# A change to a kernel

A Trainium2 kernel in raw Bass. Each change is traced through the code before it is run; then its result is given, and at the end why.

## The inputs

From the reference program:

~~~python
D_MODEL = 2048
BATCH = 1
SEQ = 256
DEPTH = 1
DEC_BATCH = 8
DEC_SEQ = 1
PAST_LEN = 2048
PAGE_SIZE = 128
HEAD_DIM = 128
N_HEADS = D_MODEL // HEAD_DIM
N_HEADS_SB = N_HEADS // 4
N_HEADS_MEM = 4
N_HEADS_DIL = N_HEADS - N_HEADS_SB - N_HEADS_MEM
W_DIL = N_HEADS_DIL * HEAD_DIM
W_SB = N_HEADS_SB * HEAD_DIM
W_MEM = N_HEADS_MEM * HEAD_DIM
PROJ_W = 3 * W_DIL + 3 * W_SB + W_MEM
DIL_PATTERNS = ((128, 1), (512, 4), (2048, 16))
WIN_MAX = max(w for w, _ in DIL_PATTERNS)
N_MEM = 256
D_FF = ((8 * D_MODEL // 3 + 255) // 256) * 256
ROPE_THETA = 10000.0
RMS_EPS = 1e-6
HALF_STEP = 0.5
Q_BLOCK = 128
ATTN_SCALE = HEAD_DIM ** -0.5
SB_BIAS_INIT = -6.0
POOL_NUM, POOL_DEN = 5, 4
kernel_name = 'hymba_dilated_stickbreak_memory_decoder_step'
~~~

The reference program's inputs, by name, type and shape:

~~~text
x_prompt: float32 [1, 256, 2048]
x_sample: float32 [8, 1, 2048]
mem_prompt: float32 [1, 256, 2048]
cache_win_k: float32 [1, 8, 2048, 8, 128]
cache_win_v: float32 [1, 8, 2048, 8, 128]
cache_sb_k: float32 [1, 160, 128, 4, 128]
cache_sb_v: float32 [1, 160, 128, 4, 128]
cache_mem_k: float32 [1, 8, 256, 4, 128]
cache_mem_v: float32 [1, 8, 256, 4, 128]
page_table: int32 [8, 16]
g_ffn1_pre: float32 [1, 2048]
w_ffn1_gu: float32 [1, 2048, 11264]
w_ffn1_down: float32 [1, 5632, 2048]
g_ffn1_post: float32 [1, 2048]
g_mix_pre: float32 [1, 2048]
w_in: float32 [1, 2048, 5120]
sb_bias: float32 [1, 4]
g_mem: float32 [1, 2048]
w_mem_kv: float32 [1, 2048, 1024]
g_out_a: float32 [1, 1024]
g_out_b: float32 [1, 512]
g_out_m: float32 [1, 512]
w_out: float32 [1, 2048, 2048]
g_mix_post: float32 [1, 2048]
g_ffn2_pre: float32 [1, 2048]
w_ffn2_gu: float32 [1, 2048, 11264]
w_ffn2_down: float32 [1, 5632, 2048]
g_ffn2_post: float32 [1, 2048]
~~~

## The kernel

This version passes the check below. Parts that the changes do not touch are left out, as marked.

~~~python
from contextlib import ExitStack
import numpy as np
import concourse.bass as bass
from concourse import mybir
F32 = mybir.dt.float32
F32R = mybir.dt.float32r
I32 = mybir.dt.int32
ACT = mybir.ActivationFunctionType
ALU = mybir.AluOpType
AX = mybir.AxisListType
P = 128
D_MODEL = 2048
SEQ = 256
DEC = 8
TOK = SEQ + DEC
KT = D_MODEL // P
D_FF = 5632
FF_STEPS = D_FF // 512
PAST = 2048
PAGE = 128
PAGES = PAST // PAGE
HD = 128
H_WIN, H_SB, H_MEM = 8, 4, 4
HEADS = H_WIN + H_SB + H_MEM
W_WIN, W_SB, W_MEM = H_WIN * HD, H_SB * HD, H_MEM * HD
N_MEM = 256
SCALE = HD ** -0.5
# ... lines 28 to 38 left out
G_MEM, G_PRE1, G_POST1, G_PREM, G_OUT, G_POSTM, G_PRE2, G_POST2 = range(0, 128, 16)
IN_GROUPS = [6, 7, 0, 1, 9, 2, 3, 4, 5, 8]
Q_GROUPS = {0: H_WIN, 2: 0, 3: 4, 4: H_WIN + H_SB}
KV_GROUPS = {1: 8, 5: 0, 6: 4, 7: 12, 8: 16, 9: 20}
# ... lines 43 to 45 left out
WIN_PARTS = [(1920, 1, 128), (0, 16, 96), (1536, 4, 96)]
TILES_B = PAGES // 2 + 3 + 1
# ... lines 48 to 54 stand in the diff
        return divmod(t, PAGES // 2)
# ... lines 56 to 70 stand in the diff
    first, last = TILES * i // (HEADS + 1), TILES * (i + 1) // (HEADS + 1)
    at = (first, first + 2, first + 4, last)
    return range(at[part], at[part + 1])
def decoder_step(nc, x_prompt, x_sample, mem_prompt, win_k, win_v, sb_k, sb_v, mem_k, mem_v, page_table,
                 gains, w_gu, w_down, w_in, sb_bias, w_mem_kv, w_out, consts, outs):
    (y_prompt, y_sample, nwk_p, nwv_p, nsk_p, nsv_p, nmk_p, nmv_p, nwk_s, nwv_s, nsk_s, nsv_s) = outs
    with ExitStack() as ctx:
        def sb(name, shape, dt=F32, where=ctx):
            return where.enter_context(nc.sbuf_tensor(name, shape, dt))
        def sem(name):
            return ctx.enter_context(nc.semaphore(name))
        raw = sb("raw", [P, RAW_SLOTS, 4, 512])
        wh = sb("wh", [P, UNIT_SLOTS, 2, 512], F32R)
        wl = sb("wl", [P, UNIT_SLOTS, 2, 512], F32R)
        with ExitStack() as part:
# ... lines 86 to 91 stand in the diff
        G = sb("G", [P, P])
        ident = sb("ident", [P, P])
        ones = sb("ones", [P, P])
# ... lines 95 to 97 left out
        win_count = sb("win_count", [P, 2, SEQ])
        sb_mask = sb("sb_mask", [P, 2, SEQ])
        part_count = sb("part_count", [P, 3])
        pick = sb("pick", [P, 4, DEC * 4])
        chosen = sb("chosen", [P, DEC])
        eps = sb("eps", [P, 2])
        r_out = sb("r_out", [P, TOK])
        bias = sb("bias", [P, H_SB])
        pages = sb("pages", [1, DEC * PAGES], I32)
        root = sb("root", [P, TOK])
        r_pre = sb("r_pre", [P, TOK])
        r_post = sb("r_post", [P, TOK])
        with ExitStack() as part:
            late_rows = sb("late_rows", [P, 2, 512], F32, part)
        sq = sb("sq", [P, 2, TOK])
        acc = sb("acc", [P, 3, TOK])
        with ExitStack() as part:
# ... lines 115 to 125 stand in the diff
        with ExitStack() as part:
            qT = sb("qT", [P, HEADS, TOK], F32, part)
        y = sb("y", [P, KT, TOK])
# ... lines 129 to 162 left out
        mem_sum = sb("mem_sum", [P, 2])
        mem_r = sb("mem_r", [P, 2])
        ps = [ctx.enter_context(nc.psum_tensor(f"ps{i}", [P, 512], F32)) for i in range(8)]
# ... lines 166 to 168 left out
        first_loaded, const_loaded, rows_loaded, mem_loaded = sem("first_loaded"), sem("const_loaded"), sem("rows_loaded"), sem("mem_loaded")
# ... lines 170 to 172 left out
        NORMS = ["ffn1", "post1", "mix", "out_a", "out_b", "out_m", "postm", "ffn2", "post2"]
        PREPS = ["mem", "ffn1", "mix", "out", "ffn2"]
        squared = {s: sem(f"squared_{s}") for s in NORMS}
# ... lines 176 to 182 stand in the diff
        g_read, silu_done, gate_ready, u_read, hh_made, hl_made, y_added = (
            [sem(f"{n}{l}") for l in range(2)]
            for n in ("g_read", "silu_done", "gate_ready", "u_read", "hh_made", "hl_made", "y_added"))
# ... lines 186 to 197 left out
        v_loaded = [sem(f"v_loaded{i}") for i in range(V_SLOTS)]
        x_parked, x_back, sample_sq = (sem(n) for n in ("x_parked", "x_back", "sample_sq"))
        UPDATES = ["mix", "ffn2", "end"]
        y_scaled = {s: sem(f"y_scaled_{s}") for s in UPDATES}
        sq_made = {s: sem(f"sq_made_{s}") for s in ("post1", "mix", "postm", "ffn2", "post2")}
        pages_summed = sem("pages_summed")
        k_used = sem("k_used")
        v_weighed, sum_taken, sum_picked = sem("v_weighed"), sem("sum_taken"), sem("sum_picked")
# ... lines 206 to 211 left out
        mem_stored, y_stored = sem("mem_stored"), sem("y_stored")
        rows_stored = [sem(f"rows_stored{i}") for i in range(4)]
        sample_out = sem("sample_out")
# ... lines 215 to 221 stand in the diff
        def unit_of(chunk):
            return 2 * chunk
        def raw_unit(c):
            chunk, n = divmod(c, 2)
            beside = CH_IN <= chunk < CH_IN + 8 or CH_OUT <= chunk < CH_OUT + 8
            return raw[:, chunk % RAW_SLOTS, n:4:2] if beside else raw[:, chunk % RAW_SLOTS, 2 * n:2 * n + 2]
# ... lines 228 to 233 stand in the diff
            return 4 * g + j if g < 2 else (4 * (g - 2) + j) % 6
        def is_sb(h):
            return H_WIN <= h < H_WIN + H_SB
        def per_head(ap, n):
            return ap.rearrange("p (b h) -> p b h", h=n)
        def halves(ap):
# ... lines 240 to 254 stand in the diff
            def load_const(tile, src):
                sp.dma_start(tile, src).then_inc(const_loaded, 16)
            def load_chunk(n, slot, src, first=False):
                if not first:
                    sp.wait_ge(lo_made, 2 * n - 6)
                sp.dma_start(raw[:, slot], src).then_inc(w_loaded[slot], 16)
            def load_pair(n, c, weights, cols, first=False):
                if not first:
                    sp.wait_ge(lo_made, 2 * n - 6)
                src = weights.rearrange("(k p) (g n) -> p g k n", p=P, n=512)[:, cols, 2 * c:2 * c + 2]
                sp.dma_start(raw[:, n % RAW_SLOTS].rearrange("p (g k) n -> p g k n", g=2), src
                             ).then_inc(w_loaded[n % RAW_SLOTS], 16)
            def load_neighbours(n, c, weights, col):
                sp.wait_ge(lo_made, 2 * n - 6)
                src = weights.rearrange("(k p) n -> p k n", p=P)[:, 2 * c:2 * c + 2, 512 * col:512 * col + 1024]
                sp.dma_start(raw[:, n % RAW_SLOTS].rearrange("p (k g) n -> p k (g n)", g=2), src
                             ).then_inc(w_loaded[n % RAW_SLOTS], 16)
            for tile, src in ((gain_rows, gains), (ident, consts["ident"]), (ones, consts["ones"])):
                sp.dma_start(tile[:], src).then_inc(first_loaded, 16)
            for t in range(2):
                sp.dma_start(x_rows[:, t], x_prompt[0, P * t:P * t + P]).then_inc(rows_loaded, 16)
            sp.dma_start(xs_rows[:], x_sample[:, 0]).then_inc(rows_loaded, 16)
# ... lines 277 to 279 left out
            for t in range(2):
                sp.dma_start(mem_space[:].rearrange("p k (t n) -> p k t n", t=2)[:, :, t],
                             mem_prompt[0, P * t:P * t + P].rearrange("p (k n) -> p k n", k=KT)
                             ).then_inc(mem_loaded, 16)
            load_const(tri[:], consts["tri"])
            load_const(cosT[:], consts["cos"])
            load_const(sinT[:], consts["sin"])
            load_const(win_count[:], consts["win_count"])
            load_const(sb_mask[:], consts["sb_mask"])
            load_const(part_count[:], consts["part_count"])
            load_const(pick[:], consts["pick"])
            load_const(bias[:], sb_bias.to_broadcast([P, H_SB]))
            load_const(pages[:], page_table.rearrange("b p -> (b p)").rearrange("(a n) -> a n", a=1))
            def ffn(l, base):
                wgu = w_gu[l][0].rearrange("(k p) n -> p k n", p=P)
                wdn = w_down[l][0].rearrange("(k p) n -> p k n", p=P)
                def gate_up(i, n):
                    for half in range(2):
                        for c in range(4):
                            load_chunk(n + 4 * half + c, c,
# ... lines 300 to 317 left out
            def load_in(n):
# ... lines 319 to 325 left out
                if n < 40:
                    src, col = win_, IN_GROUPS[g]
                else:
                    src, col = wout, g - 10
                load_chunk(CH_IN + n, c, src[:, 4 * c:4 * c + 4, 512 * col:512 * col + 512])
            def load_tile(b, k, dst, done, pool, window, memory):
                if k < PAGES // 2:
                    for j in range(2):
                        page = sp.value_load(pages[0:1, bass.ds(b * PAGES + (2 * k + j), 1)])
                        sp.dma_start(dst[:, 512 * j:512 * j + 512],
                                     pool[0][bass.ds(page, 1)].rearrange("a p h d -> p (a h d)")
                                     ).then_inc(done, 16)
                elif k < TILES_B - 1:
                    at, step, n = WIN_PARTS[k - PAGES // 2]
                    src = window[0][bass.ds(b, 1)][:, at:at + step * (n - 1) + 1:step]
                    sp.dma_start(dst[0:n], src.rearrange("a p h d -> p (a h d)")).then_inc(done, 32)
                else:
                    src = memory[0][bass.ds(b, 1)].rearrange("a (t p) h d -> p (a t) (h d)", p=P)
                    sp.dma_start(dst.rearrange("p (t n) -> p t n", t=2), src).then_inc(done, 32)
            def load_keys(t):
                b, k = key_tile(t)
                if t >= K_SLOTS:
                    sp.wait_ge(k_used, t - K_SLOTS + 1)
                load_tile(b, k, key_slot(t), k_loaded[t % K_SLOTS], sb_k, win_k, mem_k)
            for n in range(10):
                load_in(n)
            sp.wait_ge(const_loaded, 16 * 9)
            sp.wait_ge(xl_ready["mem"], KT)
            for t in range(2):
                load_keys(t)
            sp.wait_ge(squared["mix"], KT)
            sp.wait_ge(xl_ready["mix"], KT)
            sp.dma_start(x_park, xT[:].rearrange("p k t -> p (k t)")).then_inc(x_parked, 16)
            for n in range(10, 12):
                load_in(n)
            sp.wait_ge(x_parked, 16)
# ... lines 362 to 368 left out
                t += 2
            for t in range(t, TILES):
# ... lines 371 to 394 stand in the diff
                pe.wait_ge(lo_made, v + 1)
                for j in range(4):
                    if first and guard is not None:
                        guard(j)
                    out = ps[bank[j] if isinstance(bank, list) else bank + j][:, 0:width]
                    for kk in range(2):
# ... lines 401 to 404 left out
                        mm = pe.matmul(out, w_lo, rh(k0 + kk), start=False, stop=last and kk == 1)
                    if last and j < 3:
                        mm.then_inc(done, 1)
                mm.then_inc(unit_used, 1)
# ... lines 409 to 424 left out
            def sum_beside(name):
                pe.wait_ge(squared[name], KT)
                pe.matmul(ps[0][:, TOK:512], ones[:], acc[:, 0, 0:512 - TOK], start=True, stop=True,
                          skip_group_check=True)
                pe.matmul(ps[1][:, TOK:2 * TOK + TOK - 512], ones[:], acc[:, 0, 512 - TOK:TOK], start=True, stop=True,
                          skip_group_check=True).then_inc(summed, 1)
            def sum_partitions(name, bank, a=0, width=TOK):
                pe.wait_ge(squared[name], {"out_a": H_WIN, "out_b": H_SB, "out_m": H_MEM}.get(name, KT))
                pe.matmul(ps[bank][:, 0:width], ones[:], acc[:, a, 0:width], start=True, stop=True
                          ).then_inc(summed, 1)
# ... lines 435 to 446 left out
            def turn_memory(part):
                pe.wait_ge(mem_scaled, 2)
                pe.wait_ge(g_read[0], 4 * (part + 2) + 4)
                for k in range(4 * part, 4 * part + 4):
                    for t in range(2):
                        mm = pe.transpose(ps[k % 4][:, P * t:P * t + P], mem_space[:, k, P * t:P * t + P], ident[:])
                    mm.then_inc(mem_turned, 1)
            def ffn(l, base, name, guard_g, guard_u, bank_free):
# ... lines 455 to 467 left out
                def down(i, par, v, end=False):
                    def guard(q, j):
                        if q >= 2:
                            pe.wait_ge(y_added[l], i * 16 + (16 + 4 * (q - 2) + j + 1))
                        elif end:
                            pe.wait_ge(y_added[l], i * 16 + (8 + 4 * q + j + 1))
# ... lines 474 to 484 left out
                for pair in range(0, (FF_STEPS - 1) // 2):
                    i = pair * 2 + 1
                    for a in range(2):
                        v = i * 24 + (u0 - 8 + 24 * a)
# ... lines 489 to 497 stand in the diff
            ffn(0, CH_FFN1, "ffn1", lambda j: None, lambda j: None, lambda: pe.wait_ge(turn_read, KT))
            u_mem = unit_of(CH_MEM)
            def value_unit(c):
                v, slot = u_mem + 2 * c + 1, (2 * c + 1) % UNIT_SLOTS
                pe.wait_ge(lo_made, v + 1)
                for t in range(2):
                    if c == 0:
                        pe.wait_ge(y_added[0], 16 * FF_STEPS + 12 + t + 1)
                    out = ps[4 + t][:]
                    for kk in range(2):
# ... lines 508 to 511 left out
                        mm = pe.matmul(out, x_lo, wh[:, slot, kk], start=False, stop=c == 7 and kk == 1)
                    if c == 7 and t == 0:
                        mm.then_inc(memv_done, 1)
                mm.then_inc(unit_used, 1)
            for c in range(8):
# ... lines 517 to 519 left out
                unit(u_mem + 2 * c, (2 * c) % UNIT_SLOTS, lambda k: xh[:, k, 0:N_MEM], lambda k: xl[:, k, 0:N_MEM],
                     2 * c, 0, N_MEM, c == 0, c == 7, memk_done,
                     lambda j: pe.wait_ge(y_added[0], 16 * FF_STEPS + 8 + j + 1))
                value_unit(c)
            def turn_memory_keys():
                pe.wait_ge(rooted, nth("post1"))
                pe.wait_ge(memk_read, 4)
                for t in range(2):
                    for h in range(H_MEM):
                        mm = pe.transpose(ps[6 + t][:, P * h:P * h + P], memkT[:, h, P * t:P * t + P], ident[:])
# ... lines 530 to 598 left out
            def score(i):
# ... lines 600 to 607 left out
                else:
                    keys = kv[:, h, 0:SEQ] if h < H_WIN else memkT[:, h - H_WIN - H_SB]
                    for t in range(2):
                        mm = pe.matmul(ps[bank][:, SEQ * t:SEQ * t + SEQ], qT[:, h, P * t:P * t + P], keys,
                                       start=True, stop=True)
                mm.then_inc(scored, 1)
            def turn(i):
# ... lines 615 to 618 left out
                if H_WIN <= h < H_WIN + H_SB:
# ... lines 620 to 622 left out
                    mm = pe.matmul(out[:, SEQ:512], tri[:], spent[:, SEQ:512], start=True, stop=True)
                else:
                    for kt in range(2):
                        for qt in range(2):
                            mm = pe.transpose(ps[bank][:, SEQ * kt + P * qt:SEQ * kt + P * qt + P],
                                              sm[:, i % 2, qt, P * kt:P * kt + P], ident[:])
                mm.then_inc(c_made, 1)
            def weigh(i):
# ... lines 631 to 634 left out
                for kt in range(2):
# ... lines 636 to 640 left out
                    mm = pe.matmul(ps[4][:, 0:SEQ], val, pT[:, i % 2, kt], start=kt == 0, stop=kt == 1)
                mm.then_inc(o_done, 1)
            pe.wait_ge(kv_rows_made, 18)
            score(0)
            score(1)
            def weigh_values(t):
# ... lines 647 to 656 stand in the diff
                    elif k < MEM_TILE:
                        pe.wait_ge(p_ready, 3)
                        c = k - PAGES // 2
                        q, first, last = j, c == 0, c == 2
                        by = zw[0:n, 2 * c + j].rearrange("p b h -> p (b h)")
# ... lines 662 to 668 stand in the diff
                for h in range(HEADS):
                    kind = 0 if is_sb(h) else 1 + h // 4 if h < H_WIN else 3
                    at = HD * (h % 4)
                    mm = pe.matmul(ps[7][:, DEC * h:DEC * h + DEC], sums[:, 0 if is_sb(h) else 1, at:at + HD],
                                   pick[:, kind, h % 4:4 * DEC:4], start=True, stop=True)
                mm.then_inc(sum_picked, 1)
# ... lines 675 to 698 left out
            two_groups(u_out, TOK, (4, 0), (out_done, out_done),
                       (lambda j: wait_one(j, o_read, HEADS), lambda j: wait_one(j, rooted, nth("out_m"))),
                       xl_ready["out"], lambda: None)
            for g in range(2, 4):
                group(u_out + 8 * g, TOK, 4 * ((g + 1) % 2), out_done,
                      lambda j: pe.wait_ge(out_read, 4 * (g - 2) + j + 1))
# ... lines 705 to 724 stand in the diff
                if isinstance(i, int):
                    c, i = i * per + c, 0
# ... lines 727 to 735 left out
            def upper(name, k, ready, n, gain):
                act.wait_ge(ready, n)
                src = qT if name == "out" else mem_space if name == "mem" else xT
                width = N_MEM if name == "mem" else TOK
                scale = 1.0 if gain is None else G[:, gain + k:gain + k + 1]
                act.activation(xh[:, k, 0:width], src[:, k, 0:width], ACT.Copy, scale=scale
                               ).then_inc(xh_ready[name], 1)
            def take_root(name, bank, size, before, half=False, width=TOK):
                act.wait_ge(summed, nth(name))
                if before is not None:
                    act.wait_ge(r_ready, nth(before))
                f = 4.0 if half else 1.0
                act.activation(root[:, 0:width], ps[bank][:, 0:width], ACT.Sqrt, scale=f / size,
                               bias=eps[:, 1:2] if half else eps[:, 0:1]).then_inc(rooted, 1)
            def root_beside(name, before):
                act.wait_ge(summed, nth(name))
                if before is not None:
                    act.wait_ge(r_ready, nth(before))
                act.activation(root[:, 0:512 - TOK], ps[0][:, TOK:512], ACT.Sqrt, scale=1.0 / D_MODEL, bias=eps[:, 0:1])
                act.activation(root[:, 512 - TOK:TOK], ps[1][:, TOK:2 * TOK + TOK - 512], ACT.Sqrt,
                               scale=1.0 / D_MODEL, bias=eps[:, 0:1]).then_inc(rooted, 1)
# ... lines 757 to 765 stand in the diff
                        square(name, k, xT)
            act.wait_ge(eps_ready, 2)
            act.activation(mem_r[:], eps[:], ACT.Copy)
# ... lines 769 to 775 left out
            def square_memory(t):
# ... lines 777 to 779 left out
                act.activation(mem_square[:], mem_space[:, :, P * t:P * t + P], ACT.Square,
                               accum_out=mem_sum[:, t:t + 1]).then_inc(mem_squared, 1)
# ... lines 782 to 785 left out
            def scale_memory():
                act.wait_ge(mem_inverted, 1)
                for t in range(2):
                    rows_of = mem_space[:, :, P * t:P * t + P]
                    act.activation(rows_of, rows_of, ACT.Copy, scale=mem_r[:, t:t + 1]).then_inc(mem_scaled, 1)
# ... lines 791 to 799 left out
            def ffn(l, base, name, ready, ready_n, gain, before):
# ... lines 801 to 824 left out
                for pair in range(0, (FF_STEPS - 1) // 2):
                    i = pair * 2 + 1
                    for a in range(2):
# ... lines 828 to 838 left out
                        for c in range(16, 24):
                            split(at + c, i)
# ... lines 841 to 846 stand in the diff
                    if l == 0:
                        memory_upper(4 + q)
                    if q >= 1:
                        for k in range(4 * q - 4, 4 * q):
# ... lines 851 to 858 stand in the diff
                if c < 8:
                    act.wait_ge(unit_used, u_mem + 2 * c + 2)
                    upper_pair("mix", c, x_ready["mix"], 0, G_PREM)
# ... lines 862 to 868 left out
            for c in range(8):
                split(u_in + 2 * c + AHEAD)
                if c == 0:
                    for t in range(2):
                        act.wait_ge(memk_turned, t + 1)
                        act.activation(mem_out[:, t], ps[6 + t][:], ACT.Copy).then_inc(mem_rows_made, 1)
# ... lines 875 to 987 left out
            for i, (name, n) in enumerate((("out_a", W_WIN), ("out_b", W_SB), ("out_m", W_MEM))):
                act.wait_ge(summed, nth(name))
                act.wait_ge(banks_open, 1)
                act.activation(r_heads[i][:], ps[i][:, 0:TOK], ACT.Sqrt, scale=1.0 / n, bias=eps[:, 0:1]
                               ).then_inc(rooted, 1)
# ... lines 993 to 1001 left out
            for g in range(2, 4):
                for c in range(8):
                    split(u_out + 8 * g + c + AHEAD)
                    for k in ([c] if g == 2 else [8 + c // 2] if c % 2 == 1 else []):
                        square("postm", k, y, out_read, k + 1)
            for k in range(12, 16):
# ... lines 1008 to 1015 stand in the diff
            def step(ins):
                nonlocal steps
                ins.then_inc(dve_step, 1)
                steps += 1
            def settle():
                dve.wait_ge(dve_step, steps)
# ... lines 1022 to 1029 left out
            def lower(name, k, gain):
                dve.wait_ge(xh_ready[name], k + 1)
                src = qT if name == "out" else mem_space if name == "mem" else xT
# ... lines 1033 to 1037 left out
                else:
                    dve.scalar_tensor_tensor(out=xl[:, k, 0:width], in0=src[:, k, 0:width],
                                             scalar=G[:, gain + k:gain + k + 1], in1=up,
                                             op0=ALU.mult, op1=ALU.subtract).then_inc(xl_ready[name], 1)
            def invert(name, dst, width=TOK):
                dve.wait_ge(rooted, nth(name))
                dve.reciprocal(dst[:, 0:width], root[:, 0:width]).then_inc(r_ready, 1)
# ... lines 1045 to 1061 left out
            def update_pair(name, c, gain):
                if c < 8:
                    for k in (2 * c, 2 * c + 1):
                        dve.scalar_tensor_tensor(out=y[:, k], in0=y[:, k], scalar=G[:, gain + k:gain + k + 1],
                                                 in1=r_post[:], op0=ALU.mult, op1=ALU.mult
                                                 ).then_inc(y_scaled[name], 1)
            def ffn(l, base, name, gain, post_gain, then, bring_in=None):
# ... lines 1069 to 1113 left out
                if l == 0:
                    dve.wait_ge(mem_rooted, 1)
                    dve.reciprocal(mem_r[:], mem_r[:]).then_inc(mem_inverted, 1)
                take_gate(0, u0)
                take_up(0, u0, 0)
                for pair in range(0, (FF_STEPS - 1) // 2):
                    i = pair * 2 + 1
                    for a in range(2):
# ... lines 1122 to 1129 left out
                        for q in range(4):
# ... lines 1131 to 1133 left out
                            if l == 0 and i + a == FF_STEPS - 1:
                                lower_pair("mem", q, G_MEM)
                v = u0 - 8 + 24 * FF_STEPS
                for q in range(4):
                    split(v + 2 * q + AHEAD)
                    split(v + 2 * q + 1 + AHEAD)
# ... lines 1140 to 1148 stand in the diff
                split(u_mem + 2 * c + AHEAD)
                if c == 3:
                    update_pair("mix", 0, G_POST1)
                    update_pair("mix", 1, G_POST1)
# ... lines 1153 to 1157 left out
                if c == 2:
                    invert("post1", r_post)
                    dve.wait_ge(r_ready, nth("post1"))
# ... lines 1161 to 1179 left out
            def take_projection(g):
                dst, at = (qT, Q_GROUPS[g]) if g in Q_GROUPS else (kv, KV_GROUPS[g])
# ... lines 1182 to 1194 left out
            def add_turned(n, half):
# ... lines 1196 to 1200 left out
                dve.tensor_tensor(part, part, swap[:, 2 * half:2 * half + 2], ALU.add).then_inc(roped, 1)
            def take_scores(t):
# ... lines 1203 to 1207 left out
                for j in range(2):
                    for h in range(4):
# ... lines 1210 to 1216 left out
                        ins = dve.tensor_tensor_reduce(at, ps[bank][0:n, HD * h:HD * h + HD], at, 1.0, 0.0,
                                                       ALU.mult, ALU.add, z)
                ins.then_inc(k_used, 1)
            step(dve.memset(zw[:], FAR))
            settle()
            take_projection(0)
            take_projection(1)
            dve.wait_ge(const_loaded, 16 * 9)
            step(dve.tensor_tensor(cosT[:], cosT[:], r_pre[:], ALU.mult))
            step(dve.tensor_tensor(sinT[:], sinT[:], r_pre[:], ALU.mult))
            settle()
            for t in range(SB_TILES):
                take_scores(t)
# ... lines 1230 to 1237 left out
            dve.tensor_tensor(per_head(small[:, 0, 0:64], H_WIN), heads_first(qT[:, 0:H_WIN, SEQ:TOK]),
                              heads_first(kv[:, 0:H_WIN, SEQ:TOK]), ALU.mult).then_inc(new_prod, 1)
# ... lines 1240 to 1299 left out
            def first_pass(i):
# ... lines 1301 to 1328 left out
                dve.tensor_scalar(mx[:, par, 2:4], mx[:, par, 0:2], -SCALE, None, ALU.mult).then_inc(a_made, 1)
# ... lines 1330 to 1345 left out
            def mask_weights(i):
                dve.wait_ge(s_weight, 2 + i - H_WIN)
                out = pT[:, i % 2].rearrange("p t q -> p (t q)")
                dve.tensor_tensor(out, out, sb_mask[:].rearrange("p t s -> p (t s)"), ALU.mult
                                  ).then_inc(pt_made, 1)
            def take_sums(t):
# ... lines 1352 to 1359 stand in the diff
                        dve.scalar_tensor_tensor(out=total, in0=part, scalar=chosen[:, b:b + 1], in1=total,
                                                 op0=ALU.mult, op1=ALU.add).then_inc(sum_taken, 1)
            step(dve.tensor_reduce(chosen[:], pick[:, 0].rearrange("p (b h) -> p b h", h=4), AX.X, ALU.add))
            settle()
# ... lines 1364 to 1403 left out
            def normed(c):
# ... lines 1405 to 1409 left out
                if c < 8:
                    for h in (2 * c, 2 * c + 1):
                        r = r_heads[0 if h < H_WIN else 1 if h < H_WIN + H_SB else 2]
                        dve.scalar_tensor_tensor(out=qT[:, h], in0=qT[:, h],
                                                 scalar=G[:, G_OUT + h:G_OUT + h + 1], in1=r[:],
                                                 op0=ALU.mult, op1=ALU.mult).then_inc(x_ready["out"], 1)
# ... lines 1416 to 1432 left out
                    block_ready(j, out_done, g, u_out + (14 + g if g < 2 else 8 * g + 7))
                    dve.tensor_copy(y[:, 4 * g + j], ps[4 * ((g + 1) % 2) + j][:, 0:TOK]).then_inc(out_read, 1)
# ... lines 1435 to 1444 stand in the diff
            def settled(ins):
# ... lines 1446 to 1449 left out
            def squares(name, src, tiles, ready, a=0, width=TOK, before=None):
                if before is not None:
                    pool.wait_ge(summed, nth(before))
                for n, k in enumerate(tiles):
                    ready(k)
                    x = src[:, k, 0:width]
                    if n == 0:
                        pool.tensor_tensor(acc[:, a, 0:width], x, x, ALU.mult).then_inc(squared[name], 1)
                        continue
                    settled(pool.tensor_tensor(sq[:, k % 2, 0:width], x, x, ALU.mult))
                    pool.wait_ge(squared[name], n)
                    pool.tensor_tensor(acc[:, a, 0:width], acc[:, a, 0:width], sq[:, k % 2, 0:width], ALU.add
                                       ).then_inc(squared[name], 1)
                pool.wait_ge(squared[name], len(tiles))
            def add_square(name, k, before):
                if k == 0:
                    pool.wait_ge(summed, nth(before))
                pool.wait_ge(sq_made[name], k + 1)
                if k == 0:
                    pool.tensor_copy(acc[:, 0], sq[:, 0]).then_inc(squared[name], 1)
# ... lines 1470 to 1472 left out
            def update(name, before=None):
                for k in range(KT + 4):
                    if k < KT:
                        pool.wait_ge(y_scaled[name], k + 1)
                        pool.tensor_tensor(xT[:, k], xT[:, k], y[:, k], ALU.add).then_inc(x_ready[name], 1)
                    if before is not None and k % 2 == 1 and k >= 5:
                        add_square(name, k - 5, before)
                        add_square(name, k - 4, before)
# ... lines 1481 to 1527 left out
            for r in range(18):
# ... lines 1529 to 1531 left out
                if t < 2:
                    dst = dst_p[0, 0, P * t:P * t + P, col:col + 4].rearrange("s h d -> s (h d)")
                else:
                    dst = dst_s[0, :, 0, col:col + 4].rearrange("s h d -> s (h d)")
# ... lines 1536 to 1548 left out
            for k in range(KT):
                add_square("postm", k, "out_m")
            pool.wait_ge(x_back, 16)
# ... lines 1552 to 1560 stand in the diff
    f = np.float32
    p = np.arange(P)
    inv_freq = np.power(f(10000.0), -np.arange(HD // 2, dtype=f) / f(HD // 2))
    pos = np.concatenate([np.arange(SEQ), np.full(DEC, PAST)]).astype(f)
    ang = (inv_freq[:, None] * pos[None, :]).astype(f)
# ... lines 1566 to 1570 left out
    before = (s.T < q.T).astype(f)
    parts = np.zeros((P, 3), f)
    for c, (at, step, n) in enumerate(WIN_PARTS):
        back = PAST - (at + step * p[:n])
        parts[:n, c] = (back <= 128).astype(f) + ((back % 4 == 0) & (back <= 512)) + (back % 16 == 0)
    picks = np.zeros((P, 4, DEC * 4), f)
    for kind, quadrants in enumerate(((0, 1, 2, 3), (0,), (1,), (2, 3))):
        for at in quadrants:
            picks[32 * at:32 * at + 32, kind] = np.eye(32, dtype=f)
    return {
        "ident": np.eye(P, dtype=f),
        "ones": np.ones((P, P), f),
        "tri": (p[:, None] > p[None, :]).astype(f),
        "cos": np.concatenate([cos, cos]),
        "sin": np.concatenate([sin, -sin]),
        "win_count": np.ascontiguousarray(count.reshape(2, P, SEQ).transpose(1, 0, 2).astype(f)),
        "sb_mask": np.ascontiguousarray(before.reshape(2, P, SEQ).transpose(1, 0, 2)),
        "part_count": parts,
        "pick": picks,
    }
def kernel(x_prompt, x_sample, mem_prompt, cache_win_k, cache_win_v, cache_sb_k, cache_sb_v,
           cache_mem_k, cache_mem_v, page_table, g_ffn1_pre, w_ffn1_gu, w_ffn1_down, g_ffn1_post,
           g_mix_pre, w_in, sb_bias, g_mem, w_mem_kv, g_out_a, g_out_b, g_out_m, w_out, g_mix_post,
           g_ffn2_pre, w_ffn2_gu, w_ffn2_down, g_ffn2_post):
# ... lines 1595 to 1603 left out
        return nc.dram_tensor(name, a.shape, _mybir.dt.from_np(a.dtype), kind="ExternalInput").ap()
# ... lines 1605 to 1624 left out
~~~

## The check

Each version is built for the chip and then run in the instruction-level simulator with its race detector on. The run must end, and the outputs must be finite and agree with the reference within bounds. A version can fail by a data race, a semaphore race, a deadlock, NaN or inf, wrong values, a read of memory that it has not written, or a refusal by the build. The simulator fills memory that was never written with NaN and refuses most reads of bytes that still belong to an earlier tile.

## Change 1, to the kernel above

~~~diff
--- before.py
+++ after.py
@@ -48,7 +48,7 @@
 SB_TILES = DEC * PAGES // 2
 MEM_TILE = TILES_B - 1
 K_SLOTS = 6
-V_SLOTS = 7
+V_SLOTS = 10
 TILES = DEC * TILES_B
 def key_tile(t):
     if t < SB_TILES:
@@ -56,15 +56,18 @@
     t -= SB_TILES
     return (t, MEM_TILE) if t < DEC else ((t - DEC) // 3, PAGES // 2 + (t - DEC) % 3)
 def value_tile(t):
-    if t < SB_TILES:
-        return divmod(t, PAGES // 2)
-    b, k = divmod(t - SB_TILES, 4)
-    return b, PAGES // 2 + k
+    if t < PAGES // 2:
+        return 0, t
+    b, r = divmod(t - PAGES // 2, 12)
+    if b == DEC - 1:
+        return b, PAGES // 2 + r
+    return (b + 1, r // 3 * 2 + r % 3) if r % 3 < 2 else (b, PAGES // 2 + r // 3)
 def tile_rows(k):
     return WIN_PARTS[k - PAGES // 2][2] if PAGES // 2 <= k < MEM_TILE else P
+SUM_ORDER = [(0, 0)] + [(kind, b + 1 - kind) for b in range(DEC - 1) for kind in range(2)] + [(1, DEC - 1)]
 def sum_of(t):
     b, k = value_tile(t)
-    return b if k < PAGES // 2 else DEC + b
+    return SUM_ORDER.index((int(k >= PAGES // 2), b))
 def sums_ended(t):
     return [sum_of(t)] if t >= 0 and value_tile(t)[1] in (PAGES // 2 - 1, MEM_TILE) else []
 def share(i, part):
@@ -86,6 +89,7 @@
             k_cache = sb("k_cache", [P, K_SLOTS - 2, 1024], F32, part)
         with ExitStack() as part:
             sums = sb("sums", [P, 2, 512], F32, part)
+            late_values = sb("late_values", [P, 3, 1024], F32, part)
         xT = sb("xT", [P, KT, TOK])
         memkT = sb("memkT", [P, H_MEM, N_MEM])
         memv = sb("memv", [P, 2, W_MEM])
@@ -115,11 +119,16 @@
             xh = sb("xh", [P, KT, TOK], F32R, part)
             xl = sb("xl", [P, KT, TOK], F32R, part)
         with ExitStack() as part:
-            v_cache = sb("v_cache", [P, V_SLOTS, 1024], F32, part)
+            v_cache = sb("v_cache", [P, V_SLOTS - 3, 1024], F32, part)
             rows = sb("rows", [P, 2, 512], F32, part)
         with ExitStack() as part:
             out_rows = sb("out_rows", [P, 2, D_MODEL], F32, part)
-            out_rows_s = sb("out_rows_s", [DEC, D_MODEL], F32, part)
+            sample_rows = sb("sample_rows", [P, P], F32, part)
+            old_sample = sb("old_sample", [P, P], F32, part)
+            new_sample = sb("new_sample", [P, P], F32, part)
+            last_sq = sb("last_sq", [P, 4, TOK], F32, part)
+            end_root = sb("end_root", [P, 3], F32, part)
+            end_r = sb("end_r", [P, 3], F32, part)
         xh_space = sb("xh_space", [P, 2 * KT * TOK])
         with ExitStack() as part:
             x_rows = sb("x_rows", [P, 2, D_MODEL], F32, part)
@@ -176,7 +185,7 @@
         summed = sem("summed")
         rooted = sem("rooted")
         r_ready = sem("r_ready")
-        x_ready = {s: sem(f"x_ready_{s}") for s in ("mix", "out", "ffn2", "end")}
+        x_ready = {s: sem(f"x_ready_{s}") for s in ("mix", "out", "ffn2")}
         xh_ready = {s: sem(f"xh_ready_{s}") for s in PREPS}
         xl_ready = {s: sem(f"xl_ready_{s}") for s in PREPS}
         g_done, u_done, d_done = ([sem(f"{n}_done{l}") for l in range(2)] for n in "gud")
@@ -215,7 +224,8 @@
         scored, s_free, a_made, e_made, p_made, b_done, c_made, pt_made, o_done, o_read = (
             sem(n) for n in ("scored", "s_free", "a_made", "e_made", "p_made", "b_done", "c_made", "pt_made",
                              "o_done", "o_read"))
-        y_turned, y_rows_made = sem("y_turned"), [sem(f"y_rows_made{i}") for i in range(2)]
+        rows_turned, sample_gathered = sem("rows_turned"), sem("sample_gathered")
+        rows_taken_act, rows_taken_dve = sem("rows_taken_act"), sem("rows_taken_dve")
         r_heads = (r_pre, r_post, r_out)
         def nth(name):
             return NORMS.index(name) + 1
@@ -228,6 +238,9 @@
         def key_slot(t):
             s = t % K_SLOTS
             return head_space[:, 1024 * s:1024 * s + 1024] if s < 2 else k_cache[:, s - 2]
+        def value_slot(t):
+            s = t % V_SLOTS
+            return v_cache[:, s] if s < V_SLOTS - 3 else late_values[:, s - V_SLOTS + 3]
         def row_slot(n):
             return rows[:, n] if n < 2 else late_rows[:, n - 2]
         def block_bank(g, j):
@@ -240,15 +253,9 @@
             return ap.rearrange("p (b a h) -> p a b h", a=2, h=4)
         def heads_first(ap):
             return ap.rearrange("p h b -> p b h")
-        def take_rows(eng, r):
-            t, q = r % 3, r // 3
-            dst = out_rows[:, t] if t < 2 else out_rows_s
-            dst, src = dst[:, 512 * q:512 * q + 512], ps[r % 8][0:P if t < 2 else DEC, :]
-            eng.wait_ge(y_turned, r + 1)
-            if r % 2 == 0:
-                eng.activation(dst, src, ACT.Copy).then_inc(y_rows_made[0], 1)
-            else:
-                eng.tensor_copy(dst, src).then_inc(y_rows_made[1], 1)
+        PIECES = [(t, q) for t in range(2) for q in range(4)]
+        def row_piece(t, q):
+            return out_rows[:, t, 512 * q:512 * q + 512]
         block = ctx.enter_context(nc.Block())
         @block.sync
         def _(sp):
@@ -371,24 +378,23 @@
                 load_keys(t)
             sp.wait_ge(unit_used, unit_of(CH_IN + 40))
             for t in range(TILES):
+                if t == V_SLOTS - 3:
+                    sp.wait_ge(k_used, TILES)
                 if t >= V_SLOTS:
                     sp.wait_ge(v_weighed, t - V_SLOTS + 1)
-                load_tile(*value_tile(t), v_cache[:, t % V_SLOTS], v_loaded[t % V_SLOTS], sb_v, win_v, mem_v)
+                load_tile(*value_tile(t), value_slot(t), v_loaded[t % V_SLOTS], sb_v, win_v, mem_v)
             sp.wait_ge(v_weighed, TILES)
             sp.wait_ge(sum_picked, 1)
             sp.dma_start(xT[:].rearrange("p k t -> p (k t)"), x_park).then_inc(x_back, 16)
             for n in range(44, 56):
                 load_in(n)
             ffn(1, CH_FFN2)
-            for r in range(12):
-                t, q = r % 3, r // 3
-                sp.wait_ge(y_rows_made[r % 2], r // 2 + 1)
-                if t < 2:
-                    dst, src = y_prompt[0, P * t:P * t + P, 512 * q:512 * q + 512], out_rows[:, t]
-                else:
-                    dst, src = y_sample[:, 0, 512 * q:512 * q + 512], out_rows_s
-                sp.dma_start(dst, src[:, 512 * q:512 * q + 512]).then_inc(y_stored, 16)
-            sp.wait_ge(y_stored, 16 * 12)
+            for n, (t, q) in enumerate(PIECES):
+                sp.wait_ge(rows_taken_dve, 4 + n + 1)
+                sp.dma_start(y_prompt[0, P * t:P * t + P, 512 * q:512 * q + 512], row_piece(t, q)).then_inc(y_stored, 16)
+            sp.wait_ge(rows_taken_dve, 4 + 8 + 1)
+            sp.dma_start(y_sample[:, 0].rearrange("b (k p) -> (b k) p", p=P), sample_rows[:]).then_inc(y_stored, 16)
+            sp.wait_ge(y_stored, 16 * 9)
         @block.tensor
         def _(pe):
             def unit(v, slot, rh, rl, k0, bank, width, first, last, done=None, guard=None):
@@ -489,9 +495,6 @@
                         gate_up(i + a, v)
                         down(i + (a - 1), a % 2, v + 16)
                 down(FF_STEPS - 1, (FF_STEPS - 1) % 2, u0 - 8 + 24 * FF_STEPS, end=True)
-                if l == 1:
-                    pe.wait_ge(y_added[l], 16 + 16 * FF_STEPS)
-                    sum_partitions("post2", 0)
             def wait_one(j, s, n):
                 if j == 0:
                     pe.wait_ge(s, n)
@@ -647,10 +650,10 @@
                 b, k = value_tile(t)
                 n, number = tile_rows(k), sum_of(t)
                 pe.wait_ge(v_loaded[t % V_SLOTS], 32 * (t // V_SLOTS + 1))
-                if k in (0, PAGES // 2) and number >= 2:
-                    pe.wait_ge(sum_taken, number - 1)
+                if k in (0, PAGES // 2) and number >= 3:
+                    pe.wait_ge(sum_taken, number - 2)
                 for j in range(2):
-                    values = v_cache[0:n, t % V_SLOTS, 512 * j:512 * j + 512]
+                    values = value_slot(t)[0:n, 512 * j:512 * j + 512]
                     if k < PAGES // 2:
                         q, first, last = (2 * k + j) % 4, k < 2, k >= PAGES // 2 - 2
                         by = zsb[:, 2 * k + j].rearrange("p b h -> p (b h)")
@@ -662,7 +665,7 @@
                     else:
                         q, first, last = 2 + j, True, True
                         by = zm[:, j].rearrange("p b h -> p (b h)")
-                    mm = pe.matmul(ps[5 + number % 2][32 * q:32 * q + 32, :], by, values, start=first, stop=last)
+                    mm = pe.matmul(ps[5 + number % 3][32 * q:32 * q + 32, :], by, values, start=first, stop=last)
                 mm.then_inc(v_weighed, 1)
             def pick_sums():
                 pe.wait_ge(sum_taken, 2 * DEC)
@@ -705,20 +708,43 @@
             pe.wait_ge(out_read, 16)
             sum_partitions("postm", 0)
             ffn(1, CH_FFN2, "ffn2", lambda j: wait_one(j, rooted, nth("postm")), lambda j: None, lambda: None)
-            pe.wait_ge(rooted, nth("post2"))
-            for r in range(12):
-                t, q = r % 3, r // 3
-                if t == 0:
-                    pe.wait_ge(x_ready["end"], 4 * q + 4)
-                if r >= 8:
-                    pe.wait_ge(y_rows_made[r % 2], (r - 8) // 2 + 1)
-                for k in range(4):
-                    src = xT[:, 4 * q + k]
-                    if t < 2:
-                        mm = pe.transpose(ps[r % 8][:, P * k:P * k + P], src[:, P * t:P * t + P], ident[:])
-                    else:
-                        mm = pe.transpose(ps[r % 8][0:DEC, P * k:P * k + P], src[:, SEQ:TOK], ident[:])
-                mm.then_inc(y_turned, 1)
+            def turn_rows(i):
+                t, q = PIECES[i % 8]
+                source = xT if i < 8 else y
+                if i >= 8:
+                    pe.wait_ge(y_scaled["end"], 4 * q + 4)
+                if 7 <= i < 11 or i >= 15:
+                    pe.wait_ge(rows_taken_dve, i - 6 if i < 11 else i - 10)
+                elif i >= 11:
+                    pe.wait_ge(rows_taken_act, i - 10)
+                for k in range(4 * q, 4 * q + 4):
+                    mm = pe.transpose(ps[i % 7][:, P * (k % 4):P * (k % 4) + P], source[:, k, P * t:P * t + P], ident[:])
+                mm.then_inc(rows_turned, 1)
+            def sum_tokens(square, first, last):
+                sample = square[:, SEQ:TOK].rearrange("p (b a) -> p b a", a=1).to_broadcast([P, DEC, KT])
+                for n, tokens in enumerate((square[:, 0:P], square[:, P:SEQ], sample)):
+                    mm = pe.matmul(ps[7][:, n:n + 1], tokens, ones[:, 0:1], start=first and n == 0, stop=last,
+                                   skip_group_check=True)
+                return mm
+            pe.wait_ge(y_added[1], 16 * FF_STEPS + 12)
+            for i in range(4):
+                turn_rows(i)
+            pe.wait_ge(y_added[1], 16 + 16 * FF_STEPS)
+            pe.wait_ge(squared["post2"], KT - 4)
+            sum_tokens(acc[:, 0], True, False)
+            for n in range(4):
+                pe.wait_ge(sq_made["post2"], KT - 4 + n + 1)
+                mm = sum_tokens(last_sq[:, n], False, n == 3)
+                if n < 3:
+                    turn_rows(4 + n)
+            mm.then_inc(summed, 1)
+            for i in range(7, 16):
+                turn_rows(i)
+            pe.wait_ge(rows_taken_dve, 6)
+            pe.wait_ge(sample_gathered, 1)
+            pe.transpose(ps[2][:, 0:P], old_sample[:], ident[:]).then_inc(rows_turned, 1)
+            pe.wait_ge(sample_gathered, 2)
+            pe.transpose(ps[2][:, P:2 * P], new_sample[:], ident[:]).then_inc(rows_turned, 1)
         @block.scalar
         def _(act):
             def split(c, i=0, per=24):
@@ -757,9 +783,15 @@
             def square(name, k, src, ready=None, n=0):
                 if ready is not None:
                     act.wait_ge(ready, n)
-                if k >= 2:
+                last = name == "post2" and k >= KT - 4
+                if k >= 2 and not last:
                     act.wait_ge(squared[name], k - 1)
-                act.activation(sq[:, k % 2], src[:, k], ACT.Square).then_inc(sq_made[name], 1)
+                act.activation(last_sq[:, k - KT + 4] if last else sq[:, k % 2], src[:, k], ACT.Square
+                               ).then_inc(sq_made[name], 1)
+                if name == "post2":
+                    act.wait_ge(sq_made[name], k + 1)
+                    act.activation(y[:, k], y[:, k], ACT.Copy, scale=G[:, G_POST2 + k:G_POST2 + k + 1]
+                                   ).then_inc(y_scaled["end"], 1)
             def squares_behind(name, c):
                 if c >= 1:
                     for k in (2 * c - 2, 2 * c - 1):
@@ -841,6 +873,8 @@
                             if l == 0 and i + a == FF_STEPS - 1 and c % 2 == 1:
                                 memory_upper((c - 16) // 2)
                 post = ("post1", "post2")[l]
+                if l == 1:
+                    act.activation(mem_sum[:, 0:1], eps[:, 0:1], ACT.Sqrt)
                 for q in range(4):
                     for c in range(2):
                         split(u0 - 8 + 24 * FF_STEPS + 2 * q + c + AHEAD)
@@ -851,8 +885,15 @@
                             square(post, k, y, y_added[l], 16 * FF_STEPS + k + 1)
                 for k in range(12, 16):
                     square(post, k, y, y_added[l], 16 * FF_STEPS + k + 1)
-                if l == 1:
-                    take_root("post2", 0, D_MODEL, name, half=True)
+            def end_rows():
+                act.wait_ge(summed, nth("post2"))
+                act.activation(end_root[:], ps[7][:, 0:3], ACT.Sqrt, scale=4.0 / D_MODEL, bias=eps[:, 1:2]
+                               ).then_inc(rooted, 1)
+                for i in range(4, 8):
+                    act.wait_ge(rows_turned, i + 1)
+                    act.activation(row_piece(*PIECES[i]), ps[i % 7][:], ACT.Copy).then_inc(rows_taken_act, 1)
+                act.wait_ge(rows_turned, 17)
+                act.activation(sample_rows[:], ps[2][:, 0:P], ACT.Copy).then_inc(rows_taken_act, 1)
             ffn(0, CH_FFN1, "ffn1", turn_read, 0, G_PRE1, None)
             u_mem, u_in = unit_of(CH_MEM), unit_of(CH_IN)
             def mix_upper(c):
@@ -1008,8 +1049,7 @@
                 square("postm", k, y, out_read, k + 1)
             take_root("postm", 0, D_MODEL, "out_m")
             ffn(1, CH_FFN2, "ffn2", x_ready["ffn2"], 0, G_PRE2, "postm")
-            for r in range(0, 12, 2):
-                take_rows(act, r)
+            end_rows()
         @block.vector
         def _(dve):
             steps = 0
@@ -1140,9 +1180,6 @@
                     take_down(FF_STEPS - 1, q, v)
                     if l == 0:
                         lower_pair("mem", 4 + q, G_MEM)
-                if l == 1:
-                    invert(then, r_post)
-                    dve.wait_ge(r_ready, nth(then))
             ffn(0, CH_FFN1, "ffn1", G_PRE1, G_POST1, "post1")
             u_mem, u_in = unit_of(CH_MEM), unit_of(CH_IN)
             for c in range(8):
@@ -1352,8 +1389,8 @@
                 for number in sums_ended(t):
                     dve.wait_ge(v_weighed, t + 1)
                     dve.wait_ge(sum_taken, number)
-                    kind, b = divmod(number, DEC)
-                    total, part = sums[:, kind], ps[5 + number % 2][:]
+                    kind, b = SUM_ORDER[number]
+                    total, part = sums[:, kind], ps[5 + number % 3][:]
                     if b == 0:
                         dve.tensor_scalar(total, part, chosen[:, b:b + 1], None, ALU.mult).then_inc(sum_taken, 1)
                     else:
@@ -1435,10 +1472,30 @@
             invert("postm", r_post)
             dve.wait_ge(r_ready, nth("postm"))
             ffn(1, CH_FFN2, "ffn2", G_PRE2, G_POST2, "post2", lambda c: update_pair("ffn2", c, G_POSTM))
-            for c in range(8):
-                update_pair("end", c, G_POST2)
-            for r in range(1, 12, 2):
-                take_rows(dve, r)
+            dve.tensor_copy(old_sample[:].rearrange("p (b k) -> p k b", b=DEC), xT[:, :, SEQ:TOK]
+                            ).then_inc(sample_gathered, 1)
+            for i in range(4):
+                dve.wait_ge(rows_turned, i + 1)
+                dve.tensor_copy(row_piece(*PIECES[i]), ps[i % 7][:]).then_inc(rows_taken_dve, 1)
+            dve.wait_ge(rooted, nth("post2"))
+            dve.reciprocal(end_r[:], end_root[:]).then_inc(r_ready, 1)
+            dve.wait_ge(y_scaled["end"], KT)
+            dve.tensor_copy(new_sample[:].rearrange("p (b k) -> p k b", b=DEC), y[:, :, SEQ:TOK]
+                            ).then_inc(sample_gathered, 1)
+            dve.wait_ge(r_ready, nth("post2"))
+            for i in range(8, 16):
+                t, q = PIECES[i - 8]
+                dve.wait_ge(rows_turned, i + 1)
+                if t == 0:
+                    dve.wait_ge(rows_taken_dve, q + 1)
+                else:
+                    dve.wait_ge(rows_taken_act, q + 1)
+                dve.scalar_tensor_tensor(out=row_piece(t, q), in0=ps[i % 7][:], scalar=end_r[:, t:t + 1],
+                                         in1=row_piece(t, q), op0=ALU.mult, op1=ALU.add).then_inc(rows_taken_dve, 1)
+            dve.wait_ge(rows_turned, 18)
+            dve.wait_ge(rows_taken_act, 5)
+            dve.scalar_tensor_tensor(out=sample_rows[:], in0=ps[2][:, P:2 * P], scalar=end_r[:, 2:3], in1=sample_rows[:],
+                                     op0=ALU.mult, op1=ALU.add).then_inc(rows_taken_dve, 1)
         @block.gpsimd
         def _(pool):
             steps = 0
@@ -1552,9 +1609,8 @@
             update("ffn2", "postm")
             pool.memset(y[:], 0.0).then_inc(y_added[1], 16)
             ffn(1)
-            for k in range(KT):
+            for k in range(KT - 4):
                 add_square("post2", k, "ffn2")
-            update("end")
             pool.wait_ge(mem_stored, 16 * 4)
             pool.wait_ge(stored, 16 * 6)
 def shape_constants():
~~~

### Trace

1. The diff, in order.
 - V_SLOTS goes 7 to 10. `value_tile` interleaves batches, and `SUM_ORDER` renumbers the 16 sums.
 - `late_values` [P,3,1024] is added behind `sums`; `v_cache` keeps 7 slots.
 - `out_rows_s` goes; `sample_rows`, `old_sample`, `new_sample`, `last_sq`, `end_root` and `end_r` arrive.
 - `x_ready["end"]`, `y_turned` and `y_rows_made` go; `rows_turned`, `sample_gathered`, `rows_taken_act` and `rows_taken_dve` arrive.
 - SP: value slots, a wait on `k_used`, nine output stores.
 - PE: sum banks 5 to 7, `turn_rows`, `sum_tokens` in bank 7, two sample transposes in bank 2.
 - ACT: `last_sq`, in-place scaling of `y`, a Sqrt into `mem_sum`, `end_rows`.
 - DVE: `SUM_ORDER`, a new ending. Pool: 12 squares, no `update("end")`.

2. Value order by hand. t=0..7 gives (0,0..7). t=8 gives (1,0), t=9 (1,1), t=10 (0,8), t=18 (1,7), t=19 (0,11). t=91 gives (6,11), and t=92..95 gives (7,8..11). All 96 tiles occur once. `SUM_ORDER` has 1+14+1=16 entries; sum 1 ends at t=18 and sum 2 at t=19, so endings come in number order. DVE's `sum_taken >= number` matches.

3. Are sum banks reused early? Sum 3 starts at t=20 in bank 5 and waits for `sum_taken` 1, so sum 0 has been taken. Sum 4 at t=22 in bank 6 waits for 2, so sum 1 is out. Sum 15 at t=92 waits for 13, so sum 12 is out. `pick_sums` writes bank 7 after all 16. Other users of bank 7 in the head loop, and the order of `p_ready` against the now earlier t=10, are in left-out lines. The printed lines show no fault.

4. Space for the late slots. `sums` is 4096 bytes and `late_values` 12288, so 16384 together, equal to `k_cache` and below the 16896 of `xT` that follows at the same place. t=7 is the first late slot, and `if t == V_SLOTS - 3` waits for `k_used` 96, so the keys have been read. `x_park` returns after `v_weighed` 96. Slot reuse at t=10 waits for `v_weighed` 1, and `v_loaded` reaches 32 per turn. Closed.

5. The end overlay. `out_rows` is 16384 bytes, the three sample buffers 1536, `last_sq` 4224 and the two small ones 24: less than the old 24576. `last_sq` lies over `xl`. ACT writes it after `y_added[1]` 16·11+13, which follows down matmuls issued after the last gate and up reads. The Trainium skill's TensorE page says that matmuls complete in program order, so those reads are over.

6. Is `y` scaled in place before its square is read? ACT waits `sq_made >= k+1` between the Square and the scaling Copy, and `y_added` shows tile k final. PE waits `y_scaled["end"]` 4q+4 and DVE waits for 16. Pool reads only `sq`. The write to `mem_sum` has no later reader.

7. `sum_tokens`. `acc` holds tiles 0..11 at `squared["post2"]` 12; `last_sq` 0..3 follow at `sq_made` 13..16. Only the first matmul has start, which clears the bits of bank 7; columns 1 and 2 then overwrite, and later matmuls add. Sample weights repeat each token 16 times, so partition b·16+k matches `(b k)` in the store. `summed` reaches 9 once; `rooted` and `r_ready` also reach 9. The scale 4/D with `eps[:, 1:2]` keeps the half step. The values are right.

8. Piece banks. At `y_added` 16·11+12, down quarter 2 (banks 0 to 3) has been taken, so pieces 0 to 3 go to banks 0..3. After all 16, banks 4..7 are free. i=7 takes bank 0 after `rows_taken_dve` 1; i=10 bank 3 after 4; i=11 bank 4 after `rows_taken_act` 1; i=14 bank 0 after 4; i=15 bank 1 after dve 5. Each previous reader has finished. The last increment of each piece sits on its fourth transpose, so no reader meets a writer in these banks.

9. Row stores. DVE adds piece (1,q) after `rows_taken_act` q+1 and piece (0,q) after its own q+1. SP waits 5..12, then 13 for the sample; `y_stored` reaches 144. No cycle appears: DVE needs `rows_turned` 9 for its first add, and PE's i=8 needs `rows_taken_dve` 2, given earlier.

10. The two sample transposes. PE waits `rows_taken_dve` 6, so piece 9 has left bank 2. It then runs `pe.transpose(ps[2][:, 0:P], old_sample[:], ident[:]).then_inc(rows_turned, 1)`, making 17, waits `sample_gathered` 2, and writes `ps[2][:, P:2 * P]`, making 18. Does anything hold the second transpose back until ACT has read the first? ACT does `act.wait_ge(rows_turned, 17)` and reads `ps[2][:, 0:P]`.

11. Test of that question. `sample_gathered` 2 comes from DVE's `new_sample` copy, which stands before the loop over pieces 8..15 in DVE's program. `rows_taken_dve` 6 comes from the second trip of that loop, so the wait for 2 is already met when PE gets there. PE passes straight to the second transpose, while ACT, whose pieces 4..7 are long done, is released by the first. `rows_taken_act` 5 is waited for only by DVE, never by PE.

12. Bytes differ (columns 0..127 against 128..255), but both are 512-byte spans of the same 2 KiB bank 2 on all four quadrants. The Trainium skill's PSUM page says that a TensorE write and a ScalarE read in one bank and quadrant at once collide, disjoint columns included, and must be guarded by bank. No semaphore orders this pair. DVE's later read waits for both 18 and `rows_taken_act` 5, so it adds no second conflict.

13. Weighing. Slot, sum and piece reuse close on printed waits; hidden lines leave some doubt over bank 7 and `p_ready`. The fault met on the printed lines is the unordered ACT read beside PE's second sample transpose in bank 2, and program order makes overlap the normal schedule. A check that compared only bytes would let it through. The forecast is a race report for a PSUM bank conflict near the end of the run.

Verdict before the run: it fails with a data race (chance of passing: 36 in 100).

### Result

The version was refused by the build.

~~~text
AssertionError: matmul: the stationary operand (lhsT) lowers to [[792, 128], [1, 8], [0, 16]], which must be a [K, M] pattern with exactly one free dimension (got 3 dims including the partition dim); slice or rearrange lhsT so its free dims merge (the compiler back end: "RHS AP can only have one free dimension")
  line 1678, in kernel: decoder_step(nc, *args, outs)
  line 398, in decoder_step: @block.tensor
  line 734, in _: sum_tokens(acc[:, 0], True, False)
  line 726, in sum_tokens: mm = pe.matmul(ps[7][:, n:n + 1], tokens, ones[:, 0:1], start=first and n == 0, stop=last,
~~~

## Trying a fix

The build refuses the third matmul of `sum_tokens(acc[:, 0], True, False)`. `acc` has rows of 3·264 = 792 elements; `sample` takes its 8 sample tokens and repeats each 16 times, so the stationary operand lowers to [[792, 128], [1, 8], [0, 16]]. Steps 1 and 0 cannot merge into one free dimension. The change's `to_broadcast([P, DEC, KT])` set this off; the `last_sq` calls repeat it. A repair must scale each sample row without that operand. With `ones` stationary and 8 squares moving, every partition receives all 8 sums, so DVE can scale `new_sample` before its transpose. This needs no expanded copies of squares. The message does not concern step 10's bank 2 pair, but that hidden fault is mended too: the second transpose waits for `rows_taken_act` 5.

~~~diff
--- before.py
+++ after.py
@@ -128,6 +128,6 @@
             new_sample = sb("new_sample", [P, P], F32, part)
             last_sq = sb("last_sq", [P, 4, TOK], F32, part)
-            end_root = sb("end_root", [P, 3], F32, part)
-            end_r = sb("end_r", [P, 3], F32, part)
+            end_root = sb("end_root", [P, 2 + DEC], F32, part)
+            end_r = sb("end_r", [P, 2 + DEC], F32, part)
         xh_space = sb("xh_space", [P, 2 * KT * TOK])
         with ExitStack() as part:
@@ -722,9 +722,9 @@
                 mm.then_inc(rows_turned, 1)
             def sum_tokens(square, first, last):
-                sample = square[:, SEQ:TOK].rearrange("p (b a) -> p b a", a=1).to_broadcast([P, DEC, KT])
-                for n, tokens in enumerate((square[:, 0:P], square[:, P:SEQ], sample)):
-                    mm = pe.matmul(ps[7][:, n:n + 1], tokens, ones[:, 0:1], start=first and n == 0, stop=last,
-                                   skip_group_check=True)
-                return mm
+                for n, tokens in enumerate((square[:, 0:P], square[:, P:SEQ])):
+                    pe.matmul(ps[7][:, n:n + 1], tokens, ones[:, 0:1], start=first and n == 0, stop=last,
+                              skip_group_check=True)
+                return pe.matmul(ps[7][:, 2:2 + DEC], ones[:], square[:, SEQ:TOK], start=False, stop=last,
+                                 skip_group_check=True)
             pe.wait_ge(y_added[1], 16 * FF_STEPS + 12)
             for i in range(4):
@@ -745,4 +745,5 @@
             pe.transpose(ps[2][:, 0:P], old_sample[:], ident[:]).then_inc(rows_turned, 1)
             pe.wait_ge(sample_gathered, 2)
+            pe.wait_ge(rows_taken_act, 5)
             pe.transpose(ps[2][:, P:2 * P], new_sample[:], ident[:]).then_inc(rows_turned, 1)
         @block.scalar
@@ -888,5 +889,5 @@
             def end_rows():
                 act.wait_ge(summed, nth("post2"))
-                act.activation(end_root[:], ps[7][:, 0:3], ACT.Sqrt, scale=4.0 / D_MODEL, bias=eps[:, 1:2]
+                act.activation(end_root[:], ps[7][:, 0:2 + DEC], ACT.Sqrt, scale=4.0 / D_MODEL, bias=eps[:, 1:2]
                                ).then_inc(rooted, 1)
                 for i in range(4, 8):
@@ -1481,7 +1482,8 @@
             dve.reciprocal(end_r[:], end_root[:]).then_inc(r_ready, 1)
             dve.wait_ge(y_scaled["end"], KT)
-            dve.tensor_copy(new_sample[:].rearrange("p (b k) -> p k b", b=DEC), y[:, :, SEQ:TOK]
-                            ).then_inc(sample_gathered, 1)
             dve.wait_ge(r_ready, nth("post2"))
+            dve.tensor_tensor(new_sample[:].rearrange("p (b k) -> p b k", b=DEC), heads_first(y[:, :, SEQ:TOK]),
+                              end_r[:, 2:2 + DEC].rearrange("p (b a) -> p b a", a=1).to_broadcast([P, DEC, KT]),
+                              ALU.mult).then_inc(sample_gathered, 1)
             for i in range(8, 16):
                 t, q = PIECES[i - 8]
@@ -1495,6 +1497,5 @@
             dve.wait_ge(rows_turned, 18)
             dve.wait_ge(rows_taken_act, 5)
-            dve.scalar_tensor_tensor(out=sample_rows[:], in0=ps[2][:, P:2 * P], scalar=end_r[:, 2:3], in1=sample_rows[:],
-                                     op0=ALU.mult, op1=ALU.add).then_inc(rows_taken_dve, 1)
+            dve.tensor_tensor(sample_rows[:], ps[2][:, P:2 * P], sample_rows[:], ALU.add).then_inc(rows_taken_dve, 1)
         @block.gpsimd
         def _(pool):
~~~

Every stationary operand of `sum_tokens` now has one free dimension. Columns 2 to 9 of bank 7 hold the sample sums on all partitions, and `r_ready` 9 precedes their use in `new_sample`. The roots grow from 24 to 80 bytes, still inside the old space. The added wait on `rows_taken_act` 5 needs only `rows_turned` 17, given before it, so no cycle appears. The larger risk is a fault hidden by the refusal, likely in the head loop's left-out bank 7 or `p_ready` lines. Chance of passing: 66 in 100.

The patched version passed the check.

The run confirms that the build accepts the `ones[:]` stationary operand and that the values agree; the patched version was not run on a chip. The patch cures the refusal. The wait on `rows_taken_act` 5 was not tested alone, so a race report without it is unproven. It gives up the overlap of ACT's read with the second transpose, where bank 3, once free, was another place. Scaling `new_sample` now waits for `r_ready`. The risk the forecast called likely in left-out lines did not show.

## Why change 1 failed

The deciding rule is the message's: lhsT must be a [K, M] pattern with exactly one free dimension. It binds the stationary operand, and a repeat of step 0 inside a dimension of step 1 is a second one, however right its values are. Before the change, `sum_partitions("post2", 0)` passed `ones[:]` as stationary and the squares as the moving operand, each with one plain free dimension.

On a chip. The build refuses this version, so no program exists and nothing reaches a chip.

On a chip. The build refuses this version, so no program exists and nothing reaches a chip.

The trace in hindsight. Step 7 went wrong: "Sample weights repeat each token 16 times, so partition b·16+k matches `(b k)` in the store." It checked the arithmetic and the accumulate bits but assumed that this broadcast view, with its two free dimensions, is legal as a stationary operand. The kernel flattens the head-split stationary operands of its value sums, as in `zsb[:, 2 * k + j].rearrange("p b h -> p (b h)")`; here no such flattening exists.

Steps 10 to 12 hold and found a separate hazard, which the PSUM page supports. The refusal comes first, so no run shows whether the checker reports it. The patched version does not have it, because the second sample transpose waits for ACT's read. Step 13 therefore ranked a fault that no built program reached.

To carry over. When a change hands a rearranged or broadcast view to a matmul as lhsT, write out its [step, count] pairs and check that everything after the partition pair merges into one free dimension, before tracing values or order.
